# A change to a kernel

A Trainium2 kernel in Tile. Each change is traced through the code before it is run; then its result is given, and at the end why.

## The inputs

From the reference program:

~~~python
D_MODEL = 1024
BATCH = 1
SEQ = 512
DEPTH = 1
CHUNK = 64
QBLK = 128
ATT_HEADS = 16
ATT_HEAD_DIM = 64
ATT_WIDTH = ATT_HEADS * ATT_HEAD_DIM
POOL_WINDOWS = (2, 4, 8, 16)
POOL_GROUPS = len(POOL_WINDOWS)
POOL_WIDTH = D_MODEL
POOL_GROUP_DIM = POOL_WIDTH // POOL_GROUPS
SSM_EXPAND = 2
SSM_INNER = SSM_EXPAND * D_MODEL
SSM_HEAD_DIM = 64
SSM_HEADS = SSM_INNER // SSM_HEAD_DIM
SSM_GROUPS = 4
SSM_HEADS_PER_GROUP = SSM_HEADS // SSM_GROUPS
SSM_STATE = 128
SSM_CONV = 4
SSM_CONV_DIM = SSM_INNER + 2 * SSM_GROUPS * SSM_STATE
N_BRANCHES = 3
N_EXPERTS = 16
N_EXPERT_GROUPS = 4
EXPERTS_PER_GROUP = N_EXPERTS // N_EXPERT_GROUPS
TOP_K = 2
EXPERT_DFF = 512
MOE_BLOCK = 256
DEEPNORM_ALPHA = (2 * DEPTH) ** 0.25
DEEPNORM_BETA = (8 * DEPTH) ** -0.25
LN_EPS = 1e-5
RMS_EPS = 1e-6
IN_SPLITS = (ATT_WIDTH, ATT_WIDTH, ATT_WIDTH, ATT_HEADS, POOL_WIDTH,
             SSM_INNER, SSM_CONV_DIM, SSM_HEADS, N_BRANCHES * D_MODEL)
IN_WIDTH = sum(IN_SPLITS)
~~~

The reference program's inputs, by name, type and shape:

~~~text
x: float32 [1, 512, 1024]
c: float32 [1, 1024]
w_in: float32 [1, 1024, 12336]
b_forget: float32 [1, 16]
w_attn_o: float32 [1, 1024, 1024]
w_pool: float32 [1, 4, 256, 256]
pool_scale: float32 [1, 1024]
conv_w: float32 [1, 4, 3072]
conv_b: float32 [1, 3072]
dt_bias: float32 [1, 32]
a_log: float32 [1, 32]
d_skip: float32 [1, 32]
ssm_norm_w: float32 [1, 2048]
w_ssm_o: float32 [1, 2048, 1024]
w_out: float32 [1, 1024, 1024]
w_ada: float32 [1, 1024, 6144]
b_ada: float32 [1, 6144]
ln_mix_g: float32 [1, 1024]
ln_mix_b: float32 [1, 1024]
ln_ffn_g: float32 [1, 1024]
ln_ffn_b: float32 [1, 1024]
w_router: float32 [1024, 16]
b_router: float32 [16]
w_exp_gate: float32 [1, 16, 1024, 512]
w_exp_up: float32 [1, 16, 1024, 512]
w_exp_down: float32 [1, 16, 512, 1024]
~~~

## The kernel

This version passes the check below. Parts that the changes do not touch are left out, as marked.

~~~python
import math
from contextlib import nullcontext
import concourse.bass as bass
import concourse.tile as tile
from concourse import mybir
from concourse.bass import ds, IndirectOffsetOnAxis
F32 = mybir.dt.float32
F32R = mybir.dt.float32r
BF16 = mybir.dt.bfloat16
I32 = mybir.dt.int32
AF = mybir.ActivationFunctionType
OP = mybir.AluOpType
AX = mybir.AxisListType
PSUM = bass.MemoryType.PSUM
DRAM = bass.MemoryType.DRAM
P = 128
D = 1024
S = 512
NB = S // P
KD = D // P
H = 16
G = 4
E = 16
ST = 3
ALPHA = 2.0 ** 0.25
BIG = 1e30
C_ID, C_TRI, C_STR, C_BEF, C_MASK = 0, 128, 256, 384, 512
C_SEL, C_REC, C_KEY, C_G4, C_IE, C_IOB, C_PU, C_SGN, C_TA, C_TB, C_SLOT, C_N = 640, 656, 720, 736, 740, 756, 763, 769, 770, 774, 778, 906
# ... lines 29 to 34 stand in the diff
    def dump(self, name, ap, rows=None):
        if name in self.dbg:
            d = self.dbg[name]
            self.nc.sync.dma_start(d, ap)
    def pool(self, name, space=None, side="left"):
        if space is None:
            return self.tc.tile_pool(name=name, bufs=1, side=side, reuse_waits="tile")
        return self.tc.tile_pool(name=name, bufs=1, space=space)
    def ht_tiles(self):
        return [self.HT.tile([P, 4, S], F32R, name=f"ht{g}", tag=f"ht{g}", bufs=1) for g in range(4)]
    def hs(self, k):
        t = self.ht[k // 2]
        return t[:, k % 2], t[:, 2 + k % 2]
    def mm_tile(self, name="mm"):
        return self.psum.tile([P, 512], F32, name=name, tag="mm", bufs=4)
    def aux_tile(self, name="aux"):
        return self.psum.tile([P, 512], F32, name=name, tag="aux", bufs=4)
    def split(self, hi, lo, src, eng=None):
        self.nc.scalar.copy(hi, src)
        (eng or self.nc.vector).tensor_tensor(lo, src, hi.bitcast(F32), OP.subtract)
    def weights(self, src, n=2048, parts=2):
        w = self.W
        raw = w.tile([P, 2048], F32, name="raw", tag="raw", bufs=self.w_bufs[0])
        hi = w.tile([P, 2048], F32R, name="whi", tag="whi", bufs=self.w_bufs[1])
        lo = w.tile([P, 2048], F32R, name="wlo", tag="wlo", bufs=self.w_bufs[2])
        self.nc.sync.dma_start(raw[:, :n], src)
        st = n // parts
        for i in range(parts):
            s = slice(i * st, (i + 1) * st)
            self.split(hi[:, s], lo[:, s], raw[:, s])
        return hi, lo
    def mm3(self, ps, lh, ll, rh, rl, first, last):
        mm = self.nc.tensor.matmul
        mm(ps, lh, rh, start=first, stop=False)
        mm(ps, lh, rl, start=False, stop=False)
        self.last_mm = mm(ps, ll, rh, start=False, stop=last)
    def rsqrt(self, pool, var, n, eps, scale=1.0):
        t = pool.tile([P, n], F32, name="nr_v", tag="nr_v", bufs=2)
        y = pool.tile([P, n], F32, name="nr_y", tag="nr_y", bufs=2)
        self.nc.vector.tensor_scalar(t, var, scale, eps, op0=OP.mult, op1=OP.add)
        self.last_pow = self.nc.gpsimd.tensor_tensor(y, t, self.mhalf[:, :n], OP.pow)
        return y
    def ln_stats(self, pool, x):
        v = self.nc.vector
        st = pool.tile([P, 2, 6], F32, name="bst", tag="bst", bufs=2)
        for i in range(2):
            v.bn_stats(st[:, i], x[:, i * 512:(i + 1) * 512])
        mv = pool.tile([P, 2], F32, name="bmv", tag="bmv", bufs=2)
        v.bn_aggr(mv, st)
        return mv
    def proj_t(self, wt, j, ncol=256, nk=8, act=None, k0=0, ps=None, first=True, last=True):
        hi, lo = wt
        if ps is None:
            ps = self.mm_tile()
        for k in range(nk):
            c = slice(k * ncol + j * P, k * ncol + (j + 1) * P)
            a, l = self.hs(k) if act is None else (t[k0 + k] if isinstance(t, list) else t[:, k0 + k] for t in act)
            self.mm3(ps, hi[:, c], lo[:, c], a, l, first and k == 0, last and k == nk - 1)
        return ps
    def proj_n(self, wt, b):
        hi, lo = wt
        ps = self.mm_tile()
        for k in range(KD):
            c = slice(k * 256, (k + 1) * 256)
            t = slice(b * P, (b + 1) * P)
            h, l = self.hs(k)
            self.mm3(ps[:, :256], h[:, t], l[:, t], hi[:, c], lo[:, c], k == 0, k == KD - 1)
# ... lines 102 to 104 left out
    def build(self):
        with self.pool("const") as self.K, self.pool("psum", PSUM) as self.psum, \
                self.pool("dram", DRAM) as self.dr, self.pool("big") as self.big, self.pool("w") as self.W:
            self.w_bufs = (3, 2, 2)
            self.h_d = self.dr.tile([S, D], F32, name="h_d")
            self.y_d = self.dr.tile([2 * S, D], F32, name="y_d")
# ... lines 111 to 134 left out
            self.F.release()
# ... lines 136 to 160 left out
    def prologue(self):
# ... lines 162 to 165 left out
        for b in range(NB):
            x = T.tile([P, D], F32, name="x", tag="x", bufs=4)
            nc.sync.dma_start(x, self.I["x"][b * P:(b + 1) * P, :])
            xt.append(x)
        cond = self.cond = K.tile([P, KD], F32, name="cond")
        t = T.tile([P, KD], F32, name="ct")
        nc.scalar.activation(t, s[:, S_C:S_C + 8], AF.Tanh, scale=0.5)
# ... lines 173 to 175 left out
        st = T.tile([P, NB, 2, 6], F32, name="st")
        for b in range(NB):
            for i in range(2):
                nc.vector.bn_stats(st[:, b, i], xt[b][:, i * 512:(i + 1) * 512])
            nc.vector.bn_aggr(mv[:, b], st[:, b])
        rstd = self.rsqrt(T, mv[:, :, 1], NB, 1e-5)
        for b in range(NB):
            nc.vector.tensor_scalar(xt[b], xt[b], mv[:, b, 0:1], rstd[:, b:b + 1], op0=OP.subtract, op1=OP.mult)
        acc = T.tile([P, 2048], F32, name="acc")
        for k in range(KD):
            raw = self.W.tile([P, 2048], F32, name="raw", tag="raw", bufs=self.w_bufs[0])
            nc.sync.dma_start(raw, self.I["wada"][k])
            for h in range(2):
                q = slice(h * 1024, (h + 1) * 1024)
                if k == 0:
                    nc.vector.tensor_scalar(acc[:, q], raw[:, q], cond[:, 0:1], None, op0=OP.mult)
                else:
                    nc.vector.scalar_tensor_tensor(acc[:, q], raw[:, q], cond[:, k:k + 1], acc[:, q],
                                                   op0=OP.mult, op1=OP.add)
        ps = self.mm_tile()
# ... lines 196 to 202 left out
        self.split(self.fh, self.fl, self.wfd)
        for k in range(KD):
            ps = self.aux_tile()
# ... lines 206 to 209 left out
            self.split(*self.hs(k), hf)
    def decays(self):
# ... lines 212 to 214 left out
        ps = self.mm_tile()
        for k in range(KD):
            c = slice(k * 48, (k + 1) * 48)
            self.mm3(ps[:48], fh[:, c], fl[:, c], *self.hs(k), k == 0, k == KD - 1)
        zt = T.tile([48, S], F32, name="zt")
        v.tensor_scalar(zt, ps[:48], s[:48, S_B48:S_B48 + 1], self.c[:48, C_SGN:C_SGN + 1], op0=OP.add, op1=OP.mult)
        pz = self.aux_tile()
        for b in range(NB):
            nc.tensor.transpose(pz[:, b * 48:(b + 1) * 48], zt[:, b * P:(b + 1) * P], self.ident[:48, :48])
# ... lines 224 to 230 left out
        v.tensor_copy(z, pz[:, :n])
        v.scalar_tensor_tensor(a, z, -1.0, z, op0=OP.mult, op1=OP.max)
        nc.scalar.activation(a, a, AF.Exp, scale=-1.0)
# ... lines 234 to 254 left out
        ps = self.aux_tile()
        daf = da[:, :, :].rearrange("p b c -> p (b c)")
        for i, l in enumerate((self.tri, self.strict, self.ones)):
# ... lines 258 to 263 left out
        pf = self.aux_tile()
# ... lines 265 to 270 left out
        nc.scalar.activation(fr[0:16], pf[:16], AF.Copy, scale=-1.0)
        v.scalar_tensor_tensor(fr[32:48], pf[:16], -1.0, fr[0:16].bitcast(F32), op0=OP.mult, op1=OP.subtract)
    def conv(self, ps, cc, out):
# ... lines 274 to 276 left out
        nc.scalar.activation(acc, ps, AF.Identity, scale=w(3), bias=s[:, S_CB + cc:S_CB + cc + 1])
        for i in (1, 2, 3):
            nc.vector.scalar_tensor_tensor(acc[:, i:], ps[:, :S - i], w(3 - i), acc[:, i:], op0=OP.mult, op1=OP.add)
        nc.scalar.activation(out, acc, AF.Tanh, scale=0.5)
        nc.vector.scalar_tensor_tensor(out, out, 1.0, acc, op0=OP.add, op1=OP.mult)
    def ssd_proj(self, g):
        nc, T = self.nc, self.T
        xsn = T.tile([P, NB, 512], F32, name="xsn", tag="xsn", bufs=1)
        for u in range(2):
            wt = self.weights(self.I["wu"][5 * g + u])
            for j in range(2):
# ... lines 288 to 291 left out
                pt = self.aux_tile()
                for b in range(NB):
                    self.transpose(pt[:, b * P:(b + 1) * P], xst[:, b * P:(b + 1) * P])
                nc.scalar.activation(xsn[:, :, i * P:(i + 1) * P], pt[:, :].rearrange("p (b c) -> p b c", b=NB),
                                     AF.Copy, scale=0.5)
# ... lines 297 to 301 left out
        pt = self.aux_tile()
# ... lines 303 to 305 left out
        nc.scalar.activation(bmn, pt, AF.Copy, scale=0.5)
        zs = T.tile([P, NB, 512], F32, name="zs", tag="zs", bufs=1)
        for u in range(2):
            wt = self.weights(self.I["wu"][5 * g + 3 + u])
            for b in range(NB):
                ps = self.proj_n(wt, b)
                t = T.tile([P, 256], F32, name="zt", tag="ztan", bufs=2)
                nc.scalar.activation(t, ps[:, :256], AF.Tanh, scale=0.5)
                nc.vector.scalar_tensor_tensor(zs[:, b, u * 256:(u + 1) * 256], t, 1.0, ps[:, :256],
                                               op0=OP.add, op1=OP.mult)
        return xsn, bmt, cmt, bmn, zs
    def ssd_group(self, g, xsn, bmt, cmt, bmn, zs):
        nc, T, s = self.nc, self.T, self.s
        v = nc.vector
        hs = slice(g * 8, (g + 1) * 8)
# ... lines 321 to 323 left out
        yg = zs
        state = None
        for b in range(NB):
            tb = slice(b * P, (b + 1) * P)
            pc = self.aux_tile()
# ... lines 329 to 333 left out
            py = self.aux_tile()
            for q in range(2):
                h4 = slice(g * 8 + q * 4, g * 8 + q * 4 + 4)
                tb4 = self.tri[:, None, :].to_broadcast([P, 4, P])
                rs = []
                for nm, src in (("rh", self.dah.bitcast(F32)), ("rl", self.dal)):
                    r = T.tile([P, 4, P], F32R, name=nm, tag=nm, bufs=1)
                    nc.gpsimd.tensor_tensor(r, tb4, src[:, b, h4][:, :, None].to_broadcast([P, 4, P]), OP.mult)
                    rs.append(r)
                pe = self.aux_tile()
# ... lines 344 to 348 left out
                for r in range(4):
                    hc = slice((q * 4 + r) * 64, (q * 4 + r + 1) * 64)
# ... lines 351 to 354 left out
            if b:
                po = self.aux_tile()
# ... lines 357 to 360 left out
            if b < NB - 1:
                v.tensor_tensor(h8(xdt[:, :]), h8(xsn[:, b]), b8(self.dtd[:, b, hs]), OP.mult)
                pst = self.aux_tile()
                nc.tensor.matmul(pst, bmn[:, tb], xdt, start=True, stop=True)
                new = T.tile([P, 512], F32, name="st", tag="st", bufs=2)
# ... lines 366 to 371 left out
            v.tensor_tensor(yg[:, b], y, zs[:, b], OP.mult)
            nc.scalar.activation(y, yg[:, b], AF.Square, accum_out=ssq[:, b:b + 1])
        return yg, ssq
    def ssd_end(self, g, yg, ssq):
        nc, T, s = self.nc, self.T, self.s
        v = nc.vector
        rstd = self.rsqrt(T, ssq, NB, 1e-6, scale=0.25 / 512)
        v.tensor_scalar(rstd, rstd, 0.5, None, op0=OP.mult)
        for b in range(NB):
            v.tensor_scalar(yg[:, b], yg[:, b], rstd[:, b:b + 1], None, op0=OP.mult)
        yh = T.tile([P, 4, S], F32R, name="yh", tag="yh", bufs=1)
        yl = T.tile([P, 4, S], F32R, name="yl", tag="yl", bufs=1)
        for i in range(4):
            pt = self.aux_tile()
# ... lines 386 to 388 left out
            nc.scalar.activation(yh[:, i], pt, AF.Copy, scale=nw)
# ... lines 390 to 403 left out
    def gate(self, br, u, bufs=2, tag="gt", pool=None):
        wt = self.weights(self.I["wu"][36 + br * 4 + u])
        out = []
        for j in range(2):
            ps = self.proj_t(wt, j)
            t = (pool or self.T).tile([P, S], F32, name="gt", tag=tag, bufs=bufs)
            self.nc.scalar.activation(t, ps, AF.Tanh, scale=0.5)
            out.append(t)
# ... lines 412 to 430 left out
    def pool_branch(self):
# ... lines 432 to 434 left out
        raw = T.tile([P, 2048], F32, name="ra", tag="ra", bufs=4)
        nc.sync.dma_start(raw, self.I["wpool"])
        for i in range(2):
            h = slice(i * 1024, (i + 1) * 1024)
            self.split(wp[0][:, h], wp[1][:, h], raw[:, h])
        for g in range(4):
# ... lines 441 to 444 left out
            for j in range(2):
                ps = self.proj_t(wt, j)
                a = T.tile([P, 16 + S], F32, name="pa", tag="pa", bufs=3)
                u = T.tile([P, S], F32, name="pu", tag="pu", bufs=1)
# ... lines 449 to 452 left out
                while w < win:
                    n = T.tile([P, 16 + S], F32, name="pa", tag="pa", bufs=3)
                    lo = 2 * w - 1
                    v.tensor_tensor(n[:, lo:], a[:, lo:], a[:, lo - w:16 + S - w], OP.add)
# ... lines 457 to 461 left out
                self.split(ph[:, j], pl[:, j], a[:, 16:])
            self.ada_rest(g)
            gt = self.gate(1, g)
            for j in range(2):
                o = g * 2 + j
                ps = self.mm_tile()
                for k in range(2):
                    c = slice(g * 512 + k * 256 + j * P, g * 512 + k * 256 + (j + 1) * P)
                    self.mm3(ps, wp[0][:, c], wp[1][:, c], ph[:, k], pl[:, k], k == 0, k == 1)
                yp = T.tile([P, S], F32, name="yp", tag="yp", bufs=2)
                nc.scalar.activation(yp, ps, AF.Copy, scale=s[:, S_PS + o:S_PS + o + 1])
                v.scalar_tensor_tensor(yp, gt[j], 1.0, yp, op0=OP.add, op1=OP.mult)
                v.tensor_tensor(self.merged[:, o], self.merged[:, o], yp, OP.add)
        pt = self.aux_tile()
# ... lines 476 to 479 left out
    def att_branch(self):
        nc = self.nc
        v = nc.vector
        O = self.T
        al = []
        gts = []
        with self.pool("attw") as self.T:
            self.att_heads(al, O, gts)
        self.F = self.tc.alloc_tile_pool(name="wide", bufs=1, side="right", reuse_waits="tile")
        self.gm = self.mod_row(0, self.F, "yb", nc.gpsimd)
        self.gf = self.mod_row(3, self.F, "gf", nc.gpsimd)
# ... lines 491 to 493 left out
        with self.pool("attg") as self.T:
            ah = self.T.tile([P, KD, S], F32R, name="ah")
            for k in range(KD):
                nc.scalar.copy(ah[:, k], al[k])
                lo = O.tile([P, S], F32R, name="al", tag="al", bufs=KD + 1)
                v.tensor_tensor(lo, al[k], ah[:, k].bitcast(F32), OP.subtract)
                al[k] = lo
# ... lines 501 to 504 left out
            for u in range(4):
# ... lines 506 to 508 left out
                for j in range(2):
                    o = u * 2 + j
                    ps = self.proj_t(wt, j, act=(ah, al))
# ... lines 512 to 514 left out
                    for b in range(NB):
                        h, l = hb[b][:, o * P:(o + 1) * P], hb[b][:, D + o * P:D + (o + 1) * P]
                        mb = m[:, o, b * P:(b + 1) * P]
                        nc.scalar.activation(h, mb, AF.Copy, scale=0.5)
                        v.scalar_tensor_tensor(l, mb, 0.5, h.bitcast(F32), op0=OP.mult, op1=OP.subtract)
    def att_heads(self, out, O, gts):
        nc, T = self.nc, self.T
        v = nc.vector
        vn = T.tile([P, NB, D], F32, name="vn")
# ... lines 524 to 528 left out
        half = [slice(0, 64), slice(64, P)]
        k2s = []
        for hh in range(2):
            for i in range(2):
                t = T.tile([P, S], F32R, name=f"k2{hh}{i}")
                v.tensor_copy(t[half[1 - hh]], self.fr.bitcast(F32))
                k2s.append(t)
# ... lines 536 to 538 left out
        nc.scalar.dma_start(self.y_d[:, :].rearrange("(p r) (h d) -> p (r h) d", r=2 * S // P, d=S),
                            zero[:, None, :].to_broadcast([P, 2 * D // P, S]))
        pairs = [None] * KD
        for _ in self.att_pair(0, pairs):
# ... lines 543 to 545 left out
        live = {}
        for i in range(-ahead, len(items) + 1):
            j = i + ahead
            if j < len(items):
# ... lines 550 to 553 left out
                for _ in range(3):
# ... lines 555 to 561 left out
            if j % 8 == 7:
                for _ in fill:
                    pass
    def att_pair(self, c, pairs):
        nc, T = self.nc, self.T
        v = nc.vector
        half = [slice(0, 64), slice(64, P)]
        wt = self.weights(self.I["wu"][24 + c])
        pqk = []
        for j in range(2):
            ps = self.mm_tile()
            hi, lo = wt
            for k in range(KD):
                cs = slice(k * 256 + j * P, k * 256 + (j + 1) * P)
                self.mm3(ps, hi[:, cs], lo[:, cs], *self.hs(k), k == 0, k == KD - 1)
                yield
            pqk.append(ps)
        pq, pk = pqk
        ops = []
        for hh in range(2):
# ... lines 582 to 586 left out
            nc.scalar.activation(q1[a], pq[a], AF.Copy, scale=-0.125)
# ... lines 588 to 594 left out
            ops.append((q1, k1, q2, k2))
        pairs[c] = ops
    def att_gate(self, O, gts):
        hi, lo = self.weights(self.I["wu"][36])
        for j in range(2):
            ps = self.mm_tile()
            for k in range(KD):
                cs = slice(k * 256 + j * P, k * 256 + (j + 1) * P)
                self.mm3(ps, hi[:, cs], lo[:, cs], *self.hs(k), k == 0, k == KD - 1)
                yield
            t = O.tile([P, S], F32, name="gt", tag="gt", bufs=2)
            self.nc.scalar.activation(t, ps, AF.Tanh, scale=0.5)
            gts.append(t)
    def att_logits(self, item, pairs, prev):
# ... lines 609 to 613 left out
        if b == 0:
# ... lines 615 to 618 left out
            st = T.tile([P, 2 * NB], F32, name="mn", tag="mn", bufs=2)
            po = self.mm_tile()
        else:
            vv, st, po = prev["vv"], prev["st"], prev["po"]
# ... lines 623 to 628 left out
        mn, rs = st[:, b:b + 1], st[:, NB + b:NB + b + 1]
        ps = self.aux_tile()
# ... lines 631 to 635 left out
        nc.scalar.activation(l[:, :n], ps[:, :n], AF.Exp, scale=-1.0, bias=mn, accum_out=rs)
        v.reciprocal(rs, rs)
        v.tensor_scalar(l[:, :n], l[:, :n], rs, None, op0=OP.mult)
        return dict(item=item, vv=vv, st=st, po=po, ph=ph, pl=pl, l=l, n=n)
    def att_transpose(self, d):
        c, hh, b = d["item"]
        pt = self.aux_tile()
# ... lines 643 to 645 left out
        self.split(d["ph"][:, :b + 1, j], d["pl"][:, :b + 1, j], pt[:, :d["n"]].rearrange("p (k q) -> p k q", q=P))
    def att_values(self, d):
# ... lines 648 to 651 left out
        for kb in range(2 * g + 2):
            f = 1 if kb == 2 * g + 1 else 0
            q = slice((2 * g + f) * P, (2 * g + 2) * P)
# ... lines 655 to 660 left out
        if g:
            a, o = slice(hh * 64, hh * 64 + 64), slice(64 - hh * 64, 128 - hh * 64)
            tmp = self.T.tile([P, S], F32, name="l", tag="l", bufs=3)
            nc.scalar.copy(tmp[a], po[o])
            if hh == 0:
                self.att_out.append(self.att_O.tile([P, S], F32, name="al", tag="al", bufs=KD + 1))
            nc.vector.tensor_tensor(self.att_out[c][a], po[a], tmp[a], OP.add)
    def ada_rest(self, part):
# ... lines 669 to 671 left out
        if True:
            acc = self.T.tile([P, D], F32, name="acc2", tag="acc2", bufs=1)
            for kk in range(4):
                raw = self.T.tile([P, 2048], F32, name="ra", tag="ra", bufs=4)
                nc.sync.dma_start(raw, self.I["wada"][8 + part * 4 + kk])
                for i in range(2):
                    k = kk * 2 + i
                    if k == 0:
                        nc.vector.tensor_scalar(acc, raw[:, :D], self.cond[:, 0:1], None, op0=OP.mult)
                    else:
                        nc.vector.scalar_tensor_tensor(acc, raw[:, i * D:(i + 1) * D], self.cond[:, k:k + 1], acc,
                                                       op0=OP.mult, op1=OP.add)
            ps = self.aux_tile()
            for j in range(8):
                nc.tensor.matmul(ps[:, j:j + 1], acc[:, j * P:(j + 1) * P], self.ones[:, 0:1], start=True, stop=True)
            o = slice(part * 8, part * 8 + 8)
# ... lines 688 to 690 left out
    def mod_row(self, part, pool, name, eng=None):
        t = pool.tile([P, D], F32, name=name, tag=name)
        src = self.m_d[part * 8:(part + 1) * 8, :].rearrange("(o a) b -> o (a b)", o=1)
        self.md = (eng or self.nc.sync).dma_start(t, src.to_broadcast([P, D]))
        return t
    def row(self, i, F):
        t = F.tile([P, D], F32, name=f"row{i}")
        self.nc.sync.dma_start(t, self.I["rows"][i:i + 1, :].to_broadcast([P, D]))
        return t
    def out_weights(self, i):
        raw = self.fetch(self.I["wout"][i])
        g = self.gm[:, (i % 2) * 512:(i % 2) * 512 + 512][:, None, :].to_broadcast([P, 2, 512])
        for j in range(2):
            r = raw[:, j * 1024:(j + 1) * 1024].rearrange("p (k n) -> p k n", k=2)
            self.nc.gpsimd.tensor_tensor(r, r, g, OP.mult)
        self.seq2 = i < 2
        self.wo.append(self.halves(raw))
    def finish(self, X):
        nc, I = self.nc, self.I
        v = nc.vector
        self.X = X
# ... lines 712 to 719 left out
        pb = self.aux_tile()
# ... lines 721 to 727 left out
        x1 = self.x1 = self.big.tile([P, NB, D], F32, name="x1", tag="b16", bufs=1)
        lgp = self.aux_tile("lg")
# ... lines 730 to 740 left out
        for b in range(NB):
            nc.sync.dma_start(x1[:, b], I["x"][b * P:(b + 1) * P, :])
# ... lines 743 to 750 left out
        for b in range(NB):
            ps = [self.mm_tile() for _ in range(2)]
            for c, kk in ((0, 0), (1, 0), (0, 1), (1, 1)) if b == 0 else ((0, 0), (0, 1), (1, 0), (1, 1)):
                hi, lo = wt[kk * 2 + c]
                for j in range(4):
                    k = kk * 4 + j
                    kc = slice(j * 512, (j + 1) * 512)
                    hs, ls = slice(k * P, (k + 1) * P), slice(D + k * P, D + (k + 1) * P)
                    self.mm3(ps[c], self.hb[b][:, hs], self.hb[b][:, ls], hi[:, kc], lo[:, kc], k == 0, k == KD - 1)
            with self.tc.high_priority(offset=4000):
                h2, h = h, self.tok_block(X, b, ps, x1[:, b], lmg, lmb)
# ... lines 762 to 766 left out
        self.dump("x1", x1)
        with self.tc.high_priority(offset=4000):
            self.route(X, lgp[:, :NB * E].rearrange("p (b e) -> p b e", b=NB))
    def tok_block(self, X, b, ps, x1, lmg, lmb):
        v = self.nc.vector
        st = X.tile([P, 2, 6], F32, name="bst", tag="bst", bufs=2)
        mv = X.tile([P, 2], F32, name="bmv", tag="bmv", bufs=2)
        for c in range(2):
            cs = slice(c * 512, (c + 1) * 512)
            v.scalar_tensor_tensor(x1[:, cs], x1[:, cs], ALPHA, ps[c], op0=OP.mult, op1=OP.add)
            v.bn_stats(st[:, c], x1[:, cs])
        v.bn_aggr(mv, st)
        rstd = self.rsqrt(X, mv[:, 1:2], 1, 1e-5)
        self.mark0 = self.last_pow
        v.scalar_tensor_tensor(x1, x1, mv[:, 0:1], lmg, op0=OP.subtract, op1=OP.mult)
        v.scalar_tensor_tensor(x1, x1, rstd[:, 0:1], lmb, op0=OP.mult, op1=OP.add)
        mv = self.ln_stats(X, x1)
        rstd = self.rsqrt(X, mv[:, 1:2], 1, 1e-5)
        self.mark = self.last_pow
        h = X.tile([P, D], F32, name="h2", tag="h2", bufs=2)
        self.mark1 = v.tensor_scalar(h, x1, mv[:, 0:1], rstd[:, 0:1], op0=OP.subtract, op1=OP.mult)
        return h
    def tok_logits(self, X, b, h, scf, shf, wr, brow, pr):
        nc, v = self.nc, self.nc.vector
        ht = X.tile([P, KD, P], F32, name="h2t", tag="h2t", bufs=1)
        for q in range(2):
            pt = self.aux_tile()
# ... lines 794 to 798 left out
            else:
                nc.scalar.copy(o, pt)
        nc.tensor.matmul(pr, self.ones[0:1, :], brow, start=True, stop=False)
        for k in range(KD):
            nc.tensor.matmul(pr, ht[:, k], wr[:, k * E:(k + 1) * E], start=False, stop=k == KD - 1)
        eng = v if b == NB - 1 else nc.gpsimd
        for i in range(2):
            cs = slice(i * 512, (i + 1) * 512)
            with self.tc.issue_after(self.mark0.ins) if b == NB - 2 and i else nullcontext():
                eng.tensor_tensor(h[:, cs], h[:, cs], scf[:, cs], OP.mult)
                eng.tensor_tensor(h[:, cs], h[:, cs], shf[:, cs], OP.add)
        self.h_out.append(nc.scalar.dma_start(self.h_d[b * P:(b + 1) * P, :], h))
    def moe(self, X):
        nc, I = self.nc, self.I
        v = nc.vector
# ... lines 814 to 821 stand in the diff
            pj = X.tile([P, NB, 1], F32, name="pjd")
            v.tensor_copy(pj, self.pj[:, :, ds(i, 1)])
            rj = X.tile([P, NB, 4], BF16, name="rjd")
            v.tensor_copy(rj, self.R[:, :, ds(E + i, 1), :].rearrange("p b o c -> p b (o c)"))
            wi = X.tile([P, 6], I32, name="wid")
            v.tensor_copy(wi, self.widx[:, ds(i, 1), :].rearrange("p a u -> p (a u)"))
            ix = X.tile([P, 2], I32, name="ixd")
            ps = self.aux_tile()
            nc.tensor.matmul(ps[:, :2], self.ones_b[0:1, :], self.base[:, 0], start=True, stop=False)
            self.onehot(X, ps[:, 0:2], pj[:, :, 0], rj)
            v.tensor_copy(ix, ps[:, :2])
            xt = X.tile([P, D], F32, name="xt0")
            nc.gpsimd.memset(xt, 0.0)
            self.fetch_rows(xt, ix[:, 0:1])
            k = [0]
            def take():
                k[0] += 1
                return self.halves(self.fetch(None, wi[:, k[0] - 1:k[0]]))
# ... lines 840 to 847 stand in the diff
        for i in range(6, 12):
            self.raws.append(self.next_raw(i))
            if i in HB:
                self.after(self.load, self.h_out[HB[i]])
        self.used = self.flip = 0
        self.xt = [X.tile([P, D], F32, name=f"xt{i}") for i in range(2)]
        for t in self.xt:
            nc.gpsimd.memset(t, 0.0)
        self.ix = self.K.tile([P, E + 1, 2], I32, name="ix")
        with self.tc.high_priority(offset=4000):
            mark = self.slots(X, 0, 1)
            g0 = self.gather(0)
            self.slots(X, 1, 2)
            self.gather(1)
        with self.tc.issue_after(mark.ins):
            self.weigh()
            self.overflow()
        self.raws.append(self.next_raw(12))
        self.after(self.load, g0)
        self.perm = nc.values_load_multi_w_load_instructions(
            self.order[0:1, ST:], engines=[mybir.EngineType.SP], min_val=0, max_val=E - 1)[1]
        a = None
        x = self.stage_x(X, self.xt[0])
        for e in range(E - 1):
            self.slots(X, e + 2, e + 3)
            self.gather(e + 2)
            n = self.stage_a(X, x, self.take)
            x = self.stage_x(X, self.xt[(e + 1) % 2])
            if e:
                self.stage_d(X, a, self.ix[:, e - 1, 1:2], self.take)
            a = self.stage_t(X, *n)
            if e == 4:
                with self.tc.issue_after(self.silu.ins):
                    for b in range(NB):
                        nc.scalar.mul(x1[:, b], x1[:, b], ALPHA)
        keep = X.tile([P, 2048], F32R, name="raw3", tag="raw32", bufs=1)
        self.select(keep[:, D:])
        xs = [x, self.stage_x(X, self.xt[0], self.spare())]
        pg = [self.mm_tile() for _ in range(2)]
        for u in range(2):
            w = self.take()
            for c in range(2):
# ... lines 890 to 912 stand in the diff
        nc = self.nc
        self.sel = room[:, :].rearrange("p (c t) -> p c t", c=2)
        self.wy = self.K.tile([P, 2], F32, name="wy")
        pw = self.aux_tile()
        for c, pos in enumerate((self.pp[:, :, E - 1], self.pe)):
            g = self.K.tile([P, NB, P], F32, name="sel", tag="fr", bufs=1)
            pt = self.aux_tile()
            for b in range(NB):
                nc.vector.tensor_scalar(g[:, b], self.c[:, C_SLOT:C_SLOT + P], pos[:, b:b + 1], None, op0=OP.is_equal)
                self.transpose(pt[:, b * P:(b + 1) * P], g[:, b])
            for b in range(NB):
                nc.tensor.matmul(pw[:, c:c + 1], g[:, b], self.we1[:, b:b + 1], start=b == 0, stop=b == NB - 1)
            nc.scalar.copy(self.sel[:, c], pt)
        nc.vector.tensor_copy(self.wy, pw[:, :2])
    def next_raw(self, i):
# ... lines 928 to 932 left out
        raw = self.fetch(src)
        self.loads.append(self.load)
        if i >= 13:
            self.after(self.load, self.loads[-1 - OUT])
        return raw
    def take(self):
        i = self.used
        self.used += 1
        raw = self.raws[i] if i < len(self.raws) else self.next_raw(i)
        if i == 1:
            with self.tc.issue_after(self.mark.ins), self.tc.issue_after(self.mark1.ins):
                return self.halves(raw, pool=(0,))
        if i in (2, 3):
            with self.tc.issue_after(self.mark.ins):
                return self.halves(raw, pool=(0, 1))
        return self.halves(raw, pool=(1,) if i >= 4 and i % 6 == 5 else ())
    def onehot(self, X, ps, pos, R):
        nc = self.nc
        g = X.tile([P, NB, P], BF16, name="g1", tag="g1", bufs=1)
# ... lines 952 to 955 left out
    def slots(self, X, a, z):
        nc = self.nc
        ps = self.aux_tile()
# ... lines 959 to 976 left out
    def stage_x(self, X, xt, room=None):
        if room is None:
            xh, xl = (X.tile([P, KD, P], F32R, name=n, tag=n, bufs=1) for n in ("xh", "xl"))
        else:
            xh, xl = (room[:, i * D:(i + 1) * D].rearrange("p (k q) -> p k q", q=P) for i in range(2))
        for q in range(2):
            pt = self.aux_tile()
# ... lines 984 to 986 left out
            self.split(f(xh), f(xl), pt[:, :])
        return xh, xl
    def unit_a(self, ps, x, w, u):
        xh, xl = x
        hi, lo = w
        for k in range(4):
            kc = slice(k * 512, (k + 1) * 512)
            self.mm3(ps, xh[:, u * 4 + k], xl[:, u * 4 + k], hi[:, kc], lo[:, kc],
                     u == 0 and k == 0, u == 1 and k == 3)
    def stage_a(self, X, x, take):
        pg = []
        for m in range(2):
            ps = self.mm_tile()
            for u in range(2):
                self.unit_a(ps, x, take(), u)
            pg.append(ps)
        return pg
    def stage_t(self, X, g, u, room=None):
        nc = self.nc
        a = self.K.tile([P, 512], F32, name="a", tag="fr", bufs=1)
        self.silu = nc.scalar.activation(a, g, AF.Silu)
        nc.vector.tensor_tensor(a, a, u, OP.mult)
        pt = self.aux_tile()
        for k in range(4):
            self.transpose(pt[:, k * P:(k + 1) * P], a[:, k * P:(k + 1) * P])
        if room is None:
            ah, al = (X.tile([P, 4, P], F32R, name=n, tag=n, bufs=1) for n in ("ah2", "al2"))
        else:
            ah, al = (room[:, i * 512:(i + 1) * 512].rearrange("p (k q) -> p k q", q=P) for i in range(2))
        f = lambda t: t[:, :, :].rearrange("p a b -> p (a b)")
        self.split(f(ah), f(al), pt[:, :])
        return ah, al
    def stage_d(self, X, act, iy, take, last=False, out=None):
        nc = self.nc
        ah, al = act
        if self.loop:
            y = X.tile([P, D], F32, name="yb2", tag="yb2", bufs=1)
        else:
            self.flip ^= 1
            y = (X, self.F)[self.flip].tile([P, D], F32, name="yb", tag=("yb2", "yb")[self.flip], bufs=1)
        for c in range(2):
            hi, lo = take()
            ps = self.mm_tile()
            for k in range(4):
                kc = slice(k * 512, (k + 1) * 512)
                self.mm3(ps, ah[:, k], al[:, k], hi[:, kc], lo[:, kc], k == 0, k == 3)
            cs = slice(c * 512, (c + 1) * 512)
            if out is not None:
                nc.vector.scalar_tensor_tensor(y[:, cs], ps, iy, self.gf[:, cs], op0=OP.mult, op1=OP.mult)
                self.split(out[:, 0, cs], out[:, 1, cs], y[:, cs])
            elif last:
                nc.vector.tensor_tensor(y[:, cs], ps, self.gf[:, cs], OP.mult)
            else:
                nc.scalar.copy(y[:, cs], ps)
                nc.gpsimd.tensor_tensor(y[:, cs], y[:, cs], self.gf[:, cs], OP.mult)
        if out is not None:
            return
        with self.tc.issue_after(self.got.ins):
            nc.gpsimd.indirect_dma_start(out=self.y_d[:, :], out_offset=IndirectOffsetOnAxis(ap=iy, axis=0),
                                         in_=y[:, :], in_offset=None, bounds_check=2 * S - 1, oob_is_err=False)
    def begin(self, X):
        nc = self.nc
        self.ys, self.zs = [], []
        for b in range(NB):
            pool, tag, bufs = ((self.F2, "raw2", 2), (self.F2, "raw2", 2), (X, "raw4", 1), (self.W, "raw", self.w_bufs[0]))[b]
            y = pool.tile([P, 2, D], F32, name="yk", tag=tag, bufs=bufs)
# ... lines 1053 to 1098 stand in the diff
        else:
            i = "wwww"[self.seq] if self.seq < 4 else ("ffwww0123"[self.seq - 4] if self.seq < 13 else "ffzwww0123"[(self.seq - 13) % 10])
        self.seq += 1
        if i in "0123":
            return self.X.tile([P, 2048], dt, name="raw3", tag=f"raw3{i}", bufs=1)
        elif i == "z":
            return self.X.tile([P, 2048], dt, name="raw4", tag="raw4", bufs=1)
        elif i == "w":
            return self.W.tile([P, 2048], dt, name="raw", tag="raw", bufs=self.w_bufs[0])
        return self.F2.tile([P, 2048], dt, name="raw2", tag="raw2", bufs=2)
    def fetch(self, src, gather=None):
        raw = self.slot()
        if gather is None:
            self.load = self.nc.sync.dma_start(raw, src)
        else:
            self.nc.gpsimd.indirect_dma_start(out=raw[:, :], out_offset=None, in_=self.we_rows,
                                              in_offset=IndirectOffsetOnAxis(ap=gather, axis=0),
                                              bounds_check=E * 768 - 1, oob_is_err=False)
        return raw
    def halves(self, raw, pool=()):
        if self.seq2 % 2:
            hi = self.F.tile([P, 2048], F32R, name="whi2", tag="whi2", bufs=2)
            lo = self.F.tile([P, 2048], F32R, name="wlo2", tag="wlo2", bufs=2)
        else:
            hi = self.W.tile([P, 2048], F32R, name="whi", tag="whi", bufs=self.w_bufs[1])
            lo = self.W.tile([P, 2048], F32R, name="wlo", tag="wlo", bufs=self.w_bufs[2])
        self.seq2 += 1
        for i in range(2):
            sl = slice(i * 1024, (i + 1) * 1024)
            self.split(hi[:, sl], lo[:, sl], raw[:, sl], self.nc.gpsimd if i in pool else self.nc.vector)
        return hi, lo
    def route(self, X, lg):
# ... lines 1131 to 1138 left out
        NG = NB * 4
# ... lines 1140 to 1147 left out
        sel = T(NB, E)
        v.tensor_tensor(sel, pr, s[:, S_BR:S_BR + E][:, None, :].to_broadcast([P, NB, E]), OP.add)
        q = sel[:, :, :].rearrange("p b (g j) -> p (b g) j", g=4)
        first = lambda k: c[:, C_G4:C_G4 + 4][:, None, :].to_broadcast([P, k, 4])
        hi, lo, m1, m2, lm = T(NG, 2), T(NG, 2), T(NG, 1), T(NG, 1), T(NG, 1)
# ... lines 1153 to 1159 left out
        v.tensor_tensor(hi, q[:, :, 0:2], q[:, :, 2:4], OP.max)
        v.tensor_tensor(lo, q[:, :, 0:2], q[:, :, 2:4], OP.min)
        v.tensor_tensor(m1, hi[:, :, 0:1], hi[:, :, 1:2], OP.max)
        v.tensor_tensor(m2, hi[:, :, 0:1], hi[:, :, 1:2], OP.min)
        v.tensor_tensor(lm, lo[:, :, 0:1], lo[:, :, 1:2], OP.max)
        v.tensor_tensor(k0, q, bc(flat(m1), 4), OP.is_ge)
        v.tensor_tensor(m2, m2, lm, OP.max)
        v.tensor_tensor(w0, k0, first(NG), OP.mult)
# ... lines 1168 to 1173 left out
        v.tensor_tensor(ge, ge, first(NB), OP.mult)
        v.tensor_tensor(k1, w1, bc(flat(m2), 4), OP.is_ge)
        v.tensor_reduce(gy, ge, AX.X, OP.max)
        v.tensor_tensor(k1, k1, first(NG), OP.mult)
# ... lines 1178 to 1185 left out
        ps = self.aux_tile()
# ... lines 1187 to 1189 left out
        pt = self.aux_tile()
# ... lines 1191 to 1197 left out
    def weigh(self):
        v, K = self.nc.vector, self.K
        gw = self.gw = K.tile([P, 2 * NB], F32, name="gw")
        t = K.tile([P, NB, E], F32, name="wt")
        sm = K.tile([P, NB], F32, name="ws")
        for k in range(2):
            v.tensor_tensor(t, self.M[k], self.pr, OP.mult)
            v.tensor_reduce(gw[:, k * NB:(k + 1) * NB], t, AX.X, OP.add)
        v.tensor_tensor(sm, gw[:, :NB], gw[:, NB:], OP.add)
        v.reciprocal(sm, sm)
        for k in range(2):
            q = gw[:, k * NB:(k + 1) * NB]
            v.tensor_tensor(q, q, sm, OP.mult)
    def overflow(self):
# ... lines 1212 to 1236 left out
        for i, sft in enumerate((1, 2, 4, 8)):
# ... lines 1238 to 1264 left out
        last = slice(E - 1, E)
# ... lines 1266 to 1271 left out
        v.tensor_scalar(od[:, last], km, -1.0, float(E), op0=OP.mult, op1=OP.add)
# ... lines 1273 to 1278 left out
        for src, dst in ((self.p1, pp), (self.M[1], R[:, :, :E, 3])):
            v.tensor_tensor(d16, src[:, :, last].to_broadcast([P, NB, E]), src, OP.subtract)
# ... lines 1281 to 1284 left out
            if dst is pp:
                v.tensor_copy(pp[:, :, last], sum1)
            else:
                v.tensor_tensor(sum1, sum1, src[:, :, last], OP.subtract)
                v.tensor_tensor(dst[:, :, last], dst[:, :, last], sum1, OP.add)
        w1 = self.we1 = K.tile([P, NB], F32, name="we1")
        for k in range(2):
            v.tensor_tensor(d16, self.M[k], sb, OP.mult)
            v.tensor_reduce(sum1[:, :, 0], d16, AX.X, OP.add)
            gk = self.gw[:, k * NB:(k + 1) * NB]
# ... lines 1295 to 1307 left out
def _layout(inp):
# ... lines 1309 to 1320 left out
    for i, w in enumerate((2, 4, 8, 16)):
# ... lines 1322 to 1348 left out
    first = wa[:, :2048].reshape(KD, P, 2048)
    rest = wa[:, 2048:].reshape(4, 2, P, 4, D).transpose(3, 0, 2, 1, 4).reshape(16, P, 2048)
    A["wada"] = np.concatenate([first, rest], 0)
# ... lines 1352 to 1354 left out
    q0, k0, v0, f0, u0, z0, x0, d0, g0 = off[:9]
# ... lines 1356 to 1358 left out
    for i in range(G):
        us += [unit((x0 + i * 512 + j * 256, 256)) for j in range(2)]
        us.append(unit((x0 + 2048 + i * P, P), (x0 + 2560 + i * P, P)))
# ... lines 1362 to 1365 left out
    us += [unit((g0 + i * 256, 256)) for i in range(12)]
# ... lines 1367 to 1375 left out
    for m, nm in enumerate(("w_exp_gate", "w_exp_up")):
# ... lines 1377 to 1380 left out
def build(nc, arrays, dbg=None):
    I = {k: nc.dram_tensor(f"in_{k}_dram", a.shape, F32, kind="ExternalInput").ap() for k, a in arrays.items()}
    out = nc.dram_tensor("out_0_dram", (S, D), F32, kind="ExternalOutput").ap()
# ... lines 1384 to 1389 left out
def kernel(**inputs):
# ... lines 1391 to 1396 left out
    return r.results[0]["out_0_dram"].reshape(1, S, D)
~~~

## The check

Each version is built for the chip and then run in the instruction-level simulator with its race detector on. The run must end, and the outputs must be finite and agree with the reference within bounds. A version can fail by a data race, a semaphore race, a deadlock, NaN or inf, wrong values, a read of memory that it has not written, or a refusal by the build. The simulator fills memory that was never written with NaN and refuses most reads of bytes that still belong to an earlier tile. Tile gives a tile its slot at its first write; tiles of one tag take their slots in the order in which the code first writes them, while other ready work may be reordered; a deadlock over slots is found when the kernel is built. The race detector takes semaphore waits and drains, with what follows from them, as order. Queue order serves between TensorE's matmuls and transposes, except in the row-tile case below; on another engine it does not order a compute instruction's write after an earlier compute instruction's read, whatever the distance. It also counts as data races, when nothing orders them, two engines on one PSUM bank and 32-partition quadrant, reads included; two matmuls from different row tiles of one tiling mode into one bank and quadrant; and two Pool instructions in which different Q7 cores both read or both write the same 16 partitions, the cores being counted from each operand's start partition. A wait on an engine's compute instruction covers its earlier compute instructions. Most reads of SBUF or PSUM bytes last written under another tensor's name are refused, padding included.

## Change 1, to the kernel above

~~~diff
--- before.py
+++ after.py
@@ -29,6 +29,7 @@
 S_C, S_BADA, S_B48, S_ALOG, S_DSK, S_CW, S_CB, S_NW, S_PS, S_BR, S_N = 0, 8, 56, 57, 89, 121, 217, 241, 257, 265, 281
 OUT = 2
 HB = {6: 0, 7: 1, 10: 2}
+ALL = {getattr(mybir.EngineType, n) for n in ("SP", "PE", "DVE", "Activation", "Pool")}
 class Net:
     def __init__(self, tc, I, out, dbg=None):
         self.tc, self.nc, self.I, self.out, self.dbg = tc, tc.nc, I, out, dbg or {}
@@ -814,8 +815,9 @@
         self.X = X
         x1 = self.x1
         with self.tc.manual_schedule(engines={mybir.EngineType.SP}):
-            self.experts(X)
-        self.end(X)
+            t = self.experts(X)
+        with self.tc.manual_schedule(engines=ALL):
+            self.last(X, *t)
         n = nc.values_load(self.nob[0:1, 0:1], min_val=0, max_val=7)
         self.loop = True
         with self.tc.For_i(0, n, 1) as i:
@@ -840,8 +842,10 @@
             a = self.stage_t(X, *self.stage_a(X, self.stage_x(X, xt), take))
             self.stage_d(X, a, ix[:, 1:2], take, last=True)
             self.begin(X)
-            self.gated()
-            self.end(X)
+            self.gated(0, NB)
+            pz = self.sums()
+            self.spread(pz, 0, 0)
+            self.end(X, pz)
     def experts(self, X):
         nc, x1 = self.nc, self.x1
         self.raws.append(self.next_raw(5))
@@ -890,23 +894,54 @@
                 self.unit_a(pg[c], xs[c], w, u)
         self.stage_d(X, a, self.ix[:, E - 2, 1:2], self.take)
         w = [self.take() for _ in range(2)]
-        pu = [self.mm_tile() for _ in range(2)]
-        for c in range(2):
-            for u in range(2):
-                self.unit_a(pu[c], xs[c], w[u], u)
-        w = [self.take() for _ in range(2)]
+        wd = [self.take() for _ in range(2)]
         self.begin(X)
         raw = lambda n, dt: self.W.tile([P, 2048], dt, name=n, tag="raw", bufs=self.w_bufs[0])
         self.rows = raw("rows", F32)
         for i in range(2):
             nc.sync.dma_start(self.rows[:, i * D:(i + 1) * D], self.I["rows"][2 + i:3 + i, :].to_broadcast([P, D]))
-        a = [self.stage_t(X, pg[c], pu[c], keep if c else None) for c in range(2)]
+        return xs, pg, w, wd, keep
+    def last(self, X, xs, pg, w, wd, keep):
+        nc, v = self.nc, self.nc.vector
+        pu = [self.mm_tile() for _ in range(2)]
+        for u in range(2):
+            self.unit_a(pu[0], xs[0], w[u], u)
+        t = [None, None]
+        self.unit_a(pu[1], xs[1], w[0], 0)
+        t[0] = self.stage_t(X, pg[0], pu[0])
+        self.unit_a(pu[1], xs[1], w[1], 1)
         self.yx = [X.tile([P, 2, D], F32R, name="yx", tag="raw33", bufs=1),
-                   raw("yx", F32R)[:, :].rearrange("p (i d) -> p i d", i=2)]
-        for c in range(2):
-            self.stage_d(X, a[c], self.wy[:, c:c + 1], iter(w).__next__, last=True, out=self.yx[c])
-            if not c:
-                self.gated()
+                   self.W.tile([P, 2, D], F32R, name="yx", tag="raw", bufs=self.w_bufs[0])]
+        h = [slice(0, 512), slice(512, D)]
+        def down(c, i):
+            ps = self.mm_tile()
+            ah, al = t[c]
+            hi, lo = wd[i]
+            for k in range(4):
+                kc = slice(k * 512, (k + 1) * 512)
+                self.mm3(ps, ah[:, k], al[:, k], hi[:, kc], lo[:, kc], k == 0, k == 3)
+            return ps
+        def keep_y(c, i, ps):
+            y = y_[c]
+            v.scalar_tensor_tensor(y[:, h[i]], ps, self.wy[:, c:c + 1], self.gf[:, h[i]], op0=OP.mult, op1=OP.mult)
+            self.split(self.yx[c][:, 0, h[i]], self.yx[c][:, 1, h[i]], y[:, h[i]])
+        y_ = [X.tile([P, D], F32, name="yb2", tag="yb2", bufs=1), self.F.tile([P, D], F32, name="yb", tag="yb", bufs=1)]
+        ps = down(0, 0)
+        t[1] = self.stage_t(X, pg[1], pu[1], keep)
+        keep_y(0, 0, ps)
+        ps = down(0, 1)
+        self.gated(0, 1)
+        keep_y(0, 1, ps)
+        ps = down(1, 0)
+        keep_y(1, 0, ps)
+        self.gated(1, 2)
+        pz = self.sums()
+        self.spread(pz, 0, 0)
+        ps = down(1, 1)
+        self.gated(2, 3)
+        keep_y(1, 1, ps)
+        self.gated(3, 4)
+        self.end(X, pz)
     def spare(self):
         return self.slot(F32R)
     def select(self, room):
@@ -1053,46 +1088,79 @@
             nc.sync.dma_start(y, self.y_d[2 * b * P:2 * (b + 1) * P, :].rearrange("(p k) d -> p k d", k=2))
             self.ys.append(y)
             self.zs.append(X.tile([P, D], F32, name="z", tag=("xt0", "xt1", "xh", "xl")[b], bufs=1))
-    def gated(self):
-        v, gw = self.nc.vector, self.gw
-        for b in range(NB):
-            y, z = self.ys[b], self.zs[b]
-            v.scalar_tensor_tensor(z, y[:, 0], gw[:, b:b + 1], self.x1[:, b], op0=OP.mult, op1=OP.add)
-            v.scalar_tensor_tensor(z, y[:, 1], gw[:, NB + b:NB + b + 1], z, op0=OP.mult, op1=OP.add)
-    def end(self, X):
+    def gated(self, a, z):
+        nc, gw = self.nc, self.gw
+        for b in range(a, z):
+            y, o = self.ys[b], self.zs[b]
+            g0, g1 = gw[:, b:b + 1], gw[:, NB + b:NB + b + 1]
+            if b < 2:
+                for k, g in enumerate((g0, g1)):
+                    nc.scalar.mul(y[:, k], y[:, k], g)
+                    nc.gpsimd.tensor_tensor(o, y[:, k], o if k else self.x1[:, b], OP.add)
+            else:
+                nc.vector.scalar_tensor_tensor(o, y[:, 0], g0, self.x1[:, b], op0=OP.mult, op1=OP.add)
+                nc.vector.scalar_tensor_tensor(o, y[:, 1], g1, o, op0=OP.mult, op1=OP.add)
+    def sums(self):
+        return [[self.mm_tile(), self.aux_tile()] for _ in range(NB)]
+    def spread(self, pz, c, i, blocks=range(NB)):
+        h = slice(i * 512, (i + 1) * 512)
+        for b in blocks:
+            for k in range(2):
+                self.nc.tensor.matmul(pz[b][i], self.sel[:, c, b * P:(b + 1) * P], self.yx[c][:, k, h],
+                                      start=c == 0 and k == 0, stop=c == 1 and k == 1)
+    def end(self, X, pz):
         nc, v = self.nc, self.nc.vector
         lfg, lfb = self.rows[:, :D], self.rows[:, D:]
         st = X.tile([P, 4 * NB], F32, name="est")
-        h0, h1 = slice(0, 512), slice(512, D)
-        pz = [[self.mm_tile(), self.aux_tile()] for _ in range(NB)]
-        for c in range(2):
-            for b in range(NB):
-                for i in range(2):
-                    for p, h in zip(pz[b], (h0, h1)):
-                        nc.tensor.matmul(p, self.sel[:, c, b * P:(b + 1) * P], self.yx[c][:, i, h],
-                                         start=c == 0 and i == 0, stop=c == 1 and i == 1)
+        h = [slice(0, 512), slice(512, D)]
+        m, s0, s1, q = ([st[:, 4 * b + i:4 * b + i + 1] for b in range(NB)] for i in range(4))
+        r = [None] * NB
+        def add(b, i):
+            v.scalar_tensor_tensor(self.zs[b][:, h[i]], pz[b][i], 1.0, self.zs[b][:, h[i]], op0=OP.mult, op1=OP.add,
+                                   accum_out=(s0, s1)[i][b])
+        def mean(b):
+            add(b, 1)
+            v.tensor_scalar(m[b], s0[b], s1[b], -1.0 / D, op0=OP.add, op1=OP.mult)
+            nc.scalar.activation(self.ys[b][:, 1], self.zs[b], AF.Square, bias=m[b], accum_out=q[b])
+        def root(b):
+            r[b] = self.rsqrt(X, q[b], 1, 1e-5, scale=1.0 / D)
+        def norm(b):
+            v.tensor_tensor(m[b], m[b], r[b], OP.mult)
+            nc.scalar.activation(self.ys[b][:, 0], self.zs[b], AF.Identity, scale=r[b][:, 0:1], bias=m[b])
+        def gain(b):
+            o = self.ys[b][:, 0]
+            v.tensor_tensor(o, o, lfg, OP.mult)
+            for i in range(2):
+                nc.gpsimd.tensor_tensor(o[:, h[i]], o[:, h[i]], lfb[:, h[i]], OP.add)
+            nc.sync.dma_start(self.out[b * P:(b + 1) * P, :], o)
+        def first(b):
+            v.scalar_tensor_tensor(self.ys[b][:, 0], self.zs[b], m[b], lfg, op0=OP.add, op1=OP.mult)
+        def second(b):
+            o = self.ys[b][:, 0]
+            for i in range(2):
+                v.scalar_tensor_tensor(o[:, h[i]], o[:, h[i]], r[b][:, 0:1], lfb[:, h[i]], op0=OP.mult, op1=OP.add)
+                nc.sync.dma_start(self.out[b * P:(b + 1) * P, h[i]], o[:, h[i]])
+        self.spread(pz, 1, 0)
+        self.spread(pz, 0, 1)
+        self.spread(pz, 1, 1)
         for b in range(NB):
-            z, y = self.zs[b], self.ys[b]
-            m, s0, s1, q = (st[:, 4 * b + i:4 * b + i + 1] for i in range(4))
-            with self.tc.high_priority(offset=40):
-                for p, h, s in zip(pz[b], (h0, h1), (s0, s1)):
-                    v.scalar_tensor_tensor(z[:, h], p, 1.0, z[:, h], op0=OP.mult, op1=OP.add, accum_out=s)
-                v.tensor_scalar(m, s0, s1, -1.0 / D, op0=OP.add, op1=OP.mult)
-                o = y[:, 0]
-                nc.scalar.activation(y[:, 1], z, AF.Square, bias=m, accum_out=q)
-                rstd = self.rsqrt(X, q, 1, 1e-5, scale=1.0 / D)
-            if b < NB - 1:
-                v.tensor_tensor(m, m, rstd, OP.mult)
-                nc.scalar.activation(o, z, AF.Identity, scale=rstd[:, 0:1], bias=m)
-                v.tensor_tensor(o, o, lfg, OP.mult)
-                for h in (h0, h1):
-                    (v if b == 2 else nc.gpsimd).tensor_tensor(o[:, h], o[:, h], lfb[:, h], OP.add)
-                nc.sync.dma_start(self.out[b * P:(b + 1) * P, :], o)
-            else:
-                v.scalar_tensor_tensor(o, z, m, lfg, op0=OP.add, op1=OP.mult)
-                for h in (h0, h1):
-                    v.scalar_tensor_tensor(o[:, h], o[:, h], rstd[:, 0:1], lfb[:, h], op0=OP.mult, op1=OP.add)
-                    nc.sync.dma_start(self.out[b * P:(b + 1) * P, h], o[:, h])
+            add(b, 0)
+        mean(0)
+        mean(1)
+        mean(2)
+        root(0)
+        norm(0)
+        root(1)
+        mean(3)
+        norm(1)
+        first(2)
+        gain(0)
+        root(2)
+        gain(1)
+        first(3)
+        root(3)
+        second(2)
+        second(3)
     def slot(self, dt=F32):
         if self.loop:
             i = "01"[self.seq % 2]
~~~

### Trace

1. The diff, hunk by hunk.
 - `ALL` names the five engines.
 - `moe`: `experts` returns a tuple. `last(X, *t)` runs under `manual_schedule(engines=ALL)`, where previously only SP was scheduled manually and `end` lay outside the block.
 - Loop body: `gated(0, NB)`, `sums()`, `spread(pz, 0, 0)`, `end(X, pz)`.
 - `experts`: the two `pu` accumulations leave. All four weight pairs (`w`, `wd`) are taken before `begin`.
 - `last`: `unit_a`, `stage_t`, four `down` products in PSUM tag `mm`, `keep_y` into `yx`, with `gated`, `sums` and `spread` between them.
 - `gated`: blocks 0 and 1 go to ScalarE, in place on `ys`, and Pool, into `zs`; blocks 2 and 3 stay on VectorE.
 - `sums`: four `mm` tiles and four `aux` tiles. `spread`: matmuls with `sel` and `yx`.
 - `end`: split into `add`, `mean`, `root`, `norm`, `gain`, `first`, `second`.

2. Weight slots. Are four pairs alive at once too many? `halves` alternates on `seq2 % 2` between F (`whi2`, `wlo2`, bufs=2) and W (`whi`, `wlo`, `w_bufs` = 2, 2). Four consecutive takes put two pairs in each, and that fills both exactly. No further `take` comes before `down(1, 1)`. The earlier pairs are freed by the `stage_d` for E-2 and by the unit matmuls before `last`. This closes.

3. SBUF tag `raw` in W has `w_bufs[0]` = 3 slots. Late users are the block 3 `yk` from `begin`, `rows`, and the second `yx`. That is three tiles, with `yx` first written by `keep_y(1, 0, ps)`, after the other two. Earlier raw tiles end with their splits, traced in `experts`. The shape [P, 2, D] is 2048 fp32 words per partition, the size of the other users.

4. Legality of the new Pool work. `nc.gpsimd.tensor_tensor(o, y[:, k], o if k else self.x1[:, b], OP.add)` touches `zs`, `ys` and `x1`, all in SBUF. The Pool adds in `gain` take `ys` and `rows`, also SBUF. The Trainium skill's PSUM page bars GpSimd from PSUM, and none of these operands is there. Each Pool operand spans all 128 partitions from 0, so consecutive adds give each core its own 16 partitions. Both `gated` adds for one block read what ScalarE scaled in place, and Tile tracks that dependency.

5. Accumulation flags. Group `pz[b][0]` opens with c=0, k=0 in `spread(pz, 0, 0)`, continues with k=1, and closes in `spread(pz, 1, 0)` with c=1, k=1. Other matmuls come between, but each tile has its own bank: a [P, 512] F32 tile is 2 KiB. The start of another group cannot clear its written bits. `pz[b][1]` opens in `spread(pz, 0, 1)` and closes in `spread(pz, 1, 1)`. The values are sound if the instructions can run.

6. PSUM slots of tag `mm`, four in all: `tag="mm", bufs=4`. Tag `aux` has the other four, so the eight banks are fully used.
 - Entering `last`: `pg[0]`, `pg[1]` hold 2.
 - `pu[0]`, `pu[1]` are first written by `unit_a`: 4 held.
 - `stage_t(X, pg[0], pu[0])` reads `pg[0]` with Silu and `pu[0]` with the multiply: 2 held afterwards.
 - `down(0, 0)` takes one: 3 held. `stage_t(X, pg[1], pu[1], keep)` frees two: 1 held. `keep_y(0, 0, ps)` frees the remaining one: 0 held.
 - `down(0, 1)` takes one and `keep_y(0, 1, ps)` frees it. `down(1, 0)` takes one and `keep_y(1, 0, ps)` frees it: 0 held.
 Up to here each new tile can obtain a slot from a reader placed before it.

7. Next come `pz = self.sums()` and `self.spread(pz, 0, 0)`. With i=0 the matmul writes `pz[b][0]`, the `self.mm_tile()` member of each pair.
 - b=0: 1 held. b=1: 2. b=2: 3. b=3: 4 held.
 The `aux` members are not written yet, so they do not enter this count. Since a slot is given at first write, all four `mm` slots now belong to `pz[0][0]` to `pz[3][0]`.

8. The following line is `ps = down(1, 1)`, whose first statement is `ps = self.mm_tile()` and whose first matmul writes it. That is a fifth live `mm` tile. Who can free one of the four? The only reader of `pz[b][0]` is `add(b, 0)` in `end`: `v.scalar_tensor_tensor(self.zs[b][:, h[i]], pz[b][i], ...)`. No read of `pz[b][0]` stands between `spread(pz, 0, 0)` and `down(1, 1)`; `gated(1, 2)` precedes and `gated(2, 3)` touches SBUF only.

9. Could `add(0, 0)` run before `down(1, 1)`? It needs the group finished by `self.spread(pz, 1, 0)`, a TensorE stream written first in `end`, after `down(1, 1)`. Its data, `yx[1][:, k, h0]`, came from `keep_y(1, 0, ps)`, so by data alone it could go first. But `last` is inside `manual_schedule(engines=ALL)`, which includes `PE` and `DVE`. Taking that to hold each named engine to written order, TensorE must issue `down(1, 1)` before `spread(pz, 1, 0)`. VectorE has the same obstacle: `keep_y(1, 1, ps)` reads the fifth tile and is written before `add(0, 0)`.

10. The cycle: `down(1, 1)` needs an `mm` slot; the slot needs `add(0, 0)`; that needs `spread(pz, 1, 0)`; that stands behind `down(1, 1)` on TensorE. Is there an escape through `aux`? `down` asks only for tag `mm`, and tags do not share slots. Nor does any other pool cover it.

11. Remaining places. The loop body has no `down` after `sums`: `stage_d` frees its `mm` tiles before `spread`, so four `pz` tiles fit. In `end`, `nr_v` and `nr_y` have bufs=2; `root(2)` comes after `norm(0)`, the last reader of `r[0]`, and `root(3)` after `norm(1)`, the last of `r[1]`. The scalars `m`, `s0`, `s1`, `q` use separate columns per block. `gain(0)` writes `ys` behind `norm(0)` as Tile data.

12. Weighing. Weight slots, raw slots, engine legality and accumulation groups close. The fifth `mm` tile does not, and it depends on no timing: it follows from four slots and the written order. The only uncertainty is how strictly the manual schedule holds order on PE and DVE. The forecast is a slot deadlock found while the kernel is built, at the first matmul of `down(1, 1)`.

Verdict before the run: it deadlocks (chance of passing: 5 in 100).

### Result

The version deadlocked.

~~~text
DeadlockException: Deadlock detected!
Tile mm_11727 (needed by I-11728, InstMatmult from kernel.py::69) is waiting for a slot of tag 'mm' (without tag= or offset=, a tile's tag is its name) of pool 'psum' (bufs=4); all of that tag's slots are held by mm_11711, mm_11713, mm_11715, mm_11717.
If the tiles on a line above must be live at the same time, raise bufs= for their tag or give some of them another tag.
  line 1463, in kernel: build(nc, arrays)
  line 1453, in build: with tile.TileContext(nc) as tc:
~~~

## Trying a fix

Steps 7 and 8 found this fault. The message's `mm_11727` is the tile of `down(1, 1)`, and `mm_11711`, `mm_11713`, `mm_11715` and `mm_11717` are `pz[0][0]` to `pz[3][0]`, which fill bufs=4. That product needs a slot whose release precedes it.

~~~diff
--- before.py
+++ after.py
@@ -915,5 +915,5 @@
         h = [slice(0, 512), slice(512, D)]
         def down(c, i):
-            ps = self.mm_tile()
+            ps = self.aux_tile() if c and i else self.mm_tile()
             ah, al = t[c]
             hi, lo = wd[i]
~~~

At `down(1, 1)` the `aux` tiles of both `stage_t` calls are split and free, and no `pz[b][1]` is written yet. Afterwards `spread(pz, 0, 1)` asks for four `aux` slots; the last waits for the multiply in `keep_y(1, 1, ps)`, which stands earlier and needs none of those sums. No cycle remains in the count. The risk is a second fault in the fully manual schedule, or a race hidden by the failed build. Chance of passing: 80 in 100.

The patched version passed the check.

The pass confirms that giving `down(1, 1)` an `aux` slot removes the cycle, and shows no second fault in the simulator; the patched version was not run on a chip. The patch cures the fault for the check. It adds one wait: the first matmul into `pz[3][1]` now waits for the multiply in `keep_y(1, 1, ps)`. By the count, writing `down(1, 1)` together with `keep_y(1, 1, ps)` before `self.spread(pz, 0, 0)` would also serve; that was not run.

## Why change 1 failed

The deciding rule, with TensorE and VectorE held to written order by `manual_schedule(engines=ALL)`: Tile gives a slot at the first write, in written order within one tag. It comes from the check's text; the slot count comes from the code. The kernel before the change called `end` after both `stage_d` calls, so no product stood between the first write of the `mm` sums and their readers, and nothing asked for a fifth slot while they were open.

On a chip. The build stops while the instructions are being ordered, so no program exists and nothing reaches a chip.

The trace in hindsight. Steps 7 to 10 decided it, and their count holds. Step 9 rested on a guess about `manual_schedule` ("Taking that to hold each named engine to written order"). The first result agrees with it but does not show whether a free schedule would also have stopped. Step 3's claim on earlier `raw` tiles rested partly on lines left out. The patched version leaves the weight slots, `raw` slots, Pool operands and the flags of the groups as they were, and its pass is the evidence that they hold in the check.

To carry over. When partial sums are opened early so that later products can follow, count the tiles of that PSUM tag from the first write of each sum to its last reader, and check that every product written between them still finds a slot. Look at which tag each half of the sums takes, and which tag stands free at that point.
